# A change to a kernel

A Trainium2 kernel in raw Bass. Each change is traced through the code before it is run; then its result is given, and at the end why.

## The inputs

From the reference program:

~~~python
D_MODEL = 1024
BATCH = 1
SEQ = 256
DEPTH = 1
CHUNK = 64
D_CONV = D_MODEL
CONV_WIDTH = 31
SSM_EXPAND = 2
D_INNER = SSM_EXPAND * D_MODEL
HEAD_DIM = 64
N_SSM_HEADS = D_INNER // HEAD_DIM
D_STATE = 128
N_GROUPS = 4
SSM_CONV_WIDTH = 4
D_XBC = D_INNER + 2 * N_GROUPS * D_STATE
D_FF = ((8 * D_MODEL // 3 + 255) // 256) * 256
IN_COLS = 2 * D_CONV + D_INNER + D_XBC + N_SSM_HEADS + 2 * D_MODEL
NORM_EPS = 1e-6
LN_EPS = 1e-5
DEPTH_2 = 2
N_MIXERS = 2
A_HEADS = 8
A_DK = 128
A_DV = 128
A_CONV = 5
A_W = A_HEADS * A_DK
A_VW = A_HEADS * A_DV
A_CONV_CH = 2 * A_W + A_VW
A_IN = 2 * A_W + 2 * A_VW + 4 * A_HEADS
B_HEADS = 4
B_DK = 128
B_DV = 256
B_RANK = 16
B_TAU = 16.0
B_KW = B_HEADS * B_DK
B_VW = B_HEADS * B_DV
B_IN = 2 * B_KW + 2 * B_VW + 2 * B_RANK
D_FF_2 = 4 * D_MODEL
DEEPNORM_ALPHA = (2 * DEPTH_2) ** 0.25
DEEPNORM_BETA = (8 * DEPTH_2) ** -0.25
RMS_EPS = 1e-6
N_A_LAYERS = (DEPTH_2 + 1) // 2
N_B_LAYERS = DEPTH_2 // 2
F32 = jnp.float32
def setup_inputs(seed=0):
    out = dict(first_inputs(seed))
    for name, value in second_inputs(seed + 1).items():
        if name != "x":
            out[name + "_2"] = value
    return out
def setup_inputs(seed=0):
    import zlib
    import numpy as np
    out = dict(_drawn_inputs(seed))
    spreads = {}
    factors = {'b_ada_mix': 5.066,
     'conv_dw_b': 8.0,
     'conv_ln_w': 3.951,
     'conv_ln_b': 8.0,
     'ssm_conv_b': 8.0,
     'd_skip': 8.0,
     'ssm_norm_w': 2.867,
     'b_ada_ffn': 4.08,
     'a_norm_g_2': 8.0,
     'b_gate_b_2': 5.967,
     'b_norm_g_2': 8.0}
    for name, (base, spread) in spreads.items():
        noise = np.random.default_rng([zlib.crc32(name.encode()), seed]).standard_normal(out[name].shape)
        drawn = base * np.exp(spread * noise) if base else spread * noise
        out[name] = __import__('jax').numpy.asarray(drawn.astype(out[name].dtype))
    for name, factor in factors.items():
        out[name] = (out[name] * factor).astype(out[name].dtype)
    return out
~~~

## The kernel

This version passes the check below. Parts that the changes do not touch are left out, as marked.

~~~python
import math
from contextlib import ExitStack
import concourse.bass as bass
from concourse import mybir
F32 = mybir.dt.float32
F32R = mybir.dt.float32r
I32 = mybir.dt.int32
ALU = mybir.AluOpType
ACT = mybir.ActivationFunctionType
P = 128
T = 256
NT = T // P
D = 1024
DT = D // P
# ... lines 15 to 17 left out
NH = 32
# ... lines 19 to 27 left out
B_HEADS = 4
# ... lines 29 to 31 left out
def ds(a, n):
    return bass.ds(a, n)
class Chain:
    def __init__(self, eng, sem):
        self.eng, self.sem, self.n, self.off = eng, sem, 0, 0
    def link(self, ins):
        self.tick(ins)
        self.wait()
    def tick(self, ins):
        ins.then_inc(self.sem, 1)
        self.n += 1
    def wait(self, back=0):
        self.eng.wait_ge(self.sem, self.n - back + self.off)
    def loop(self, j, per, times):
        self.start, self.per, self.times = self.n, per, times
        self.off = j * per
    def done(self):
        assert self.n - self.start == self.per, (self.n - self.start, self.per)
        self.n, self.off = self.start + self.per * self.times, 0
class Section:
    def __init__(self, name, src, nb, kts=(KT,), lo="vector"):
        self.name, self.src, self.nb, self.kts = name, src, nb, list(kts)
        self.lo = lo
        self.flat = False
        self.chunks = len(self.kts)
def program(nc, a, out):
# ... lines 58 to 96 left out
    SEC = {s.name: s for s in SECS}
    for k in ("conv_b", "conv_a", "xbc", "z", "g", "conv_out", "ssm_out", "w_out", "ffn_in", "a_qkv"):
        SEC[k].flat = True
# ... lines 100 to 106 left out
    before = None
    for s in SECS:
        s.pos, s.ada = [], []
        s.g0, s.w0, s.t0, s.o0 = len(order), w, t, o
# ... lines 111 to 121 left out
        before = s
    before.next = None
# ... lines 124 to 151 left out
    with ExitStack() as ctx:
        TILE = T * 4
        base = (nc.sbuf_base + 63) // 64 * 64
        def at(name, tile, shape, dt=F32):
            return nc.alloc_sbuf_tensor_at(name, shape, dt, offset=base + int(tile * TILE))
        def psum(name, shape):
            return ctx.enter_context(nc.psum_tensor(name, shape, F32))
        def sem(name):
            return ctx.enter_context(nc.semaphore(name))
# ... lines 161 to 163 left out
        X = at("X", 64, [P, DT, T])
        H = at("H", 72, [P, DT, T])
        HH = at("HH", 80, [P, DT, T], F32R)
        HL = at("HL", 88, [P, DT, T], F32R)
        maskf = at("maskf", 96, [P, 3 * P])
        maskb = at("maskb", 97.5, [P, 3 * P])
        slo = at("slo", 99, [P, 2 * P])
        suo = at("suo", 100, [P, 2 * P])
        ident = at("ident", 101, [P, P])
        ones = maskf[:, P:2 * P]
# ... lines 174 to 189 left out
        def ar(name, tile, shape, dt=F32):
            return at(name, AR + tile, shape, dt)
# ... lines 192 to 195 left out
        XBC = ar("XBC", 22, [P, 24, T])
# ... lines 197 to 207 left out
        ADAG = ar("ADAG", 54, [P, D])
# ... lines 209 to 219 left out
        acc = psum("acc", [P, 4, 512])
        pm = psum("pm", [P, 4, 512])
# ... lines 222 to 226 left out
        acc_free = sem("acc_free")
        vchain, achain, gchain = sem("vchain"), sem("achain"), sem("gchain")
# ... lines 229 to 234 left out
        n_xc, n_mean, n_sq, n_sum, n_std, n_t, n_hh, n_hl = (sem(f"norm_{k}") for k in
                                                   ("xc", "mean", "sq", "sum", "std", "t", "hh", "hl"))
        ln_ok, full_ok, conv_ok, o_ok = sem("ln_ok"), sem("full_ok"), sem("conv_ok"), sem("o_ok")
# ... lines 238 to 242 left out
        def param(name, ap, n):
            prow[name] = sum(r[1] for r in rows)
            rows.append((ap, n))
# ... lines 246 to 251 left out
        param("conv_ln_w", vec(a["conv_ln_w"][0]), 8)
        param("conv_ln_b", vec(a["conv_ln_b"][0]), 8)
        param("conv_dw_b", vec(a["conv_dw_b"][0]), 8)
        param("ssm_conv_b", vec(a["ssm_conv_b"][0]), 24)
        param("ssm_norm_w", vec(a["ssm_norm_w"][0]), 16)
        param("norm_ffn_w", vec(a["norm_ffn_w"][0]), 8)
        param("final_norm_w", vec(a["final_norm_w"]), 8)
        param("ssm_conv_w", a["ssm_conv_w"][0].rearrange("w (t p) -> (w t) p", p=P), SW * 24)
        param("conv_dw_w", a["conv_dw_w"][0].rearrange("w (t p) -> (w t) p", p=P), CW * DT)
# ... lines 261 to 267 stand in the diff
        NPT = -(-NPAR // P)
        assert NPT <= 6
        def pc(name, i, n=1):
            return par[:, ds(i + prow[name], n)]
        pieces, r0 = [], 0
        for ap, n in rows:
            done = 0
            while done < n:
# ... lines 276 to 287 left out
        def _(sp):
# ... lines 289 to 298 left out
            def load_ada(n):
# ... lines 300 to 302 left out
                dst = raw[:, gb % 4].rearrange("p k c -> p (k c)")
                if b >= 8:
                    dst = dst.rearrange("p (k c) -> p k c", k=2)
# ... lines 306 to 329 left out
        def split_hi(act, s, b, u, h):
# ... lines 331 to 337 left out
        def split_lo(v, s, b, u, h):
# ... lines 339 to 346 left out
        def split_section(eng, split, s, evac, chain=None, per=0, extra=None):
            ahead = s.hi_ahead if split is split_hi else s.lo_done
            next_ahead = s.next and s.next.name != "ffn_in" and (split is split_hi or s.next.ahead)
            if split and not ahead:
                if split is split_lo:
                    eng.wait_ge(raw_used, 2 * s.w0)
                for h in range(2):
                    split(eng, s, 0, 0, h)
            def body(b, u, last, j):
                for h in range(2):
                    if split and not last:
                        split(eng, s, b + 1, u + 1, h)
                    elif split and next_ahead:
                        split(eng, s.next, 0, 0, h)
                if evac and (u + 1) % s.chunks == 0:
                    for h in range(2):
                        evac(b, u, h, j)
                if extra:
                    extra(b)
            over_blocks(eng, s, body, chain, per)
# ... lines 367 to 399 left out
        def pe_section(pe, s, rhs, tok_major=False, free=None, ready=None, after=None):
            pe.wait_ge(acc_free, s.o0 + 4)
            block_ = pe_block(pe, s, rhs, tok_major, free, ready)
            def body(b, u, last, j):
                block_(b, u, last, j)
                if after:
                    after(b)
            over_blocks(pe, s, body)
# ... lines 408 to 468 left out
        HN = {"mix": 0, "ffn": 1, "final": 2, "gdn": 3, "ln1_0": 4, "ln2_0": 5, "gla": 6, "ln1_1": 7, "ln2_1": 8}
        FULL = {"mix": 0, "final": 1, "ln1_0": 2, "ln2_0": 3, "ln1_1": 4}
# ... lines 471 to 491 left out
        def norm_act(act, name, shift, dst=None, between=None):
# ... lines 493 to 517 left out
        def inv_sqrt(act, dst, x, size, eps, done):
            act.activation(dst, x, ACT.Ln, bias=sc[:, eps:eps + 1], scale=1.0 / size).then_inc(ln_ok, 1)
            ln_count[0] += 1
            act.wait_ge(ln_ok, ln_count[0])
            act.activation(dst, dst, ACT.Exp, scale=-0.5).then_inc(done, 1)
        ln_count = [0]
        def norm_dve(v, name, scale, shift, between=None):
# ... lines 525 to 559 left out
        SQX = ar("SQX", 72, [P, DT, T])
# ... lines 561 to 564 left out
        QKV, ZA = GB[:, 0:24], GB[:, 24:32]
# ... lines 566 to 583 left out
        DX = [at(f"DX{u}", 46 + 16 * u, [P, 4, P]) for u in range(2)]
# ... lines 585 to 587 left out
        KX = [ar(f"KX{u}", 70 - 48 * u, [P, 4, P]) for u in range(2)]
        VN = [ar(f"VN{u}", 84 + 4 * u, [P, 2, 4, P]) for u in range(2)]
        HR = ar("HR", 72, [P, DT, T])
        M2 = [ar(f"M2{u}", 2 * u, [P, 4 * P]) for u in range(2)]
# ... lines 592 to 609 stand in the diff
        ws3 = ar("ws3", 93, [P, DT, NH])
        dt_in = sem("dt_in")
        dt_p, sp_x, sp_e = sem("dt_p"), sem("sp_x"), sem("sp_e")
        ez = sem("ez")
# ... lines 614 to 624 left out
        hid_lo = sem("hid_lo")
# ... lines 626 to 628 left out
        l2_sq, l2_sum, l2_std = (sem(k) for k in ("l2_sq", "l2_sum", "l2_std"))
# ... lines 630 to 632 left out
        vt_p, vt_ok, kk_p, kq_p, at_ok, kx_ok, qd_ok, dx_ok, am_ok, id_ok = (sem(k) for k in (
            "vt_p", "vt_ok", "kk_p", "kq_p", "at_ok", "kx_ok", "qd_ok", "dx_ok", "am_ok", "id_ok"))
        p_p, ps_ok, v_p, vw_p, xy_ok, xz_ok, m2_ok = (sem(k) for k in (
            "p_p", "ps_ok", "v_p", "vw_p", "xy_ok", "xz_ok", "m2_ok"))
# ... lines 637 to 646 stand in the diff
        bet = small("bet", 2 * 16)[:].rearrange("p (t c) -> p t c", t=NT)
        gd = small("gd", 2 * 16)[:].rearrange("p (t c) -> p t c", t=NT)
        XA, ab_, nb = small("XA", 32), small("ab_", 16), small("nb", 16)
        EV = {"xbc": 0, "ffn_in": 24, "a_qkv": 46, "mlp1_0": 70, "mlp1_1": 102}
        def y_bank(q):
            return (acc[:, 3] if q % 2 else pm[:, 2])[:, 0:T]
        def bank(u, i):
            return (pm if u else acc)[:, i]
# ... lines 655 to 664 left out
        def ffn_in_pe(pe):
            s = SEC["ffn_in"]
            def free(b, u, h, j):
# ... lines 668 to 670 left out
                else:
                    pe.wait_ge(acc_free, 4 * m + s.o0 + 2 * h + 2)
# ... lines 673 to 679 left out
            pe_section(pe, s, hrhs, free=free, after=rest_sums3, ready=(lambda k: pe.wait_ge(n_hh, 8 * HN["ffn"] + k + 1),
                                                                lambda k: pe.wait_ge(n_hl, 8 * HN["ffn"] + k + 1)))
        @block.gpsimd
        def _(pool):
            c = Chain(pool, gchain)
            c.link(pool.memset(ident[:], 0.0))
            c.link(pool.affine_select(out=ident[:].bitcast(F32R), in_=ident[:], compare_op=ALU.not_equal, fill=1.0, base=0,
                                      pattern=[[-1, P]], channel_multiplier=1))
            pool.nop().then_inc(masks, 1)
            def tri(ap, cm, step, base_):
                c.link(pool.affine_select(out=ap.bitcast(F32R), in_=ap, compare_op=ALU.is_ge, fill=0.0, base=base_,
                                          pattern=[[step, P]], channel_multiplier=cm))
# ... lines 692 to 710 left out
            for lv in range(7):
                b = 1 << lv
                n_ = P // (2 * b)
                for d in range(2):
# ... lines 715 to 718 left out
                    c.link(pool.affine_select(out=v, in_=v, compare_op=ALU.is_ge, fill=0.0, base=-lo_,
                                              pattern=[[-2 * b, n_], [0, b]], channel_multiplier=1))
                    c.link(pool.affine_select(out=v, in_=v, compare_op=ALU.is_ge, fill=0.0, base=hi_,
                                              pattern=[[2 * b, n_], [0, b]], channel_multiplier=-1))
                c.link(pool.tensor_tensor(gm[:, lv], lm[:, 0], lm[:, 1], ALU.add))
            c.link(pool.memset(on128[:], 1.0 / P))
            pool.nop().then_inc(mask2, 1)
            lo_section(SEC["a_qkv"])
            lo_section(SEC["a_z"])
            for g in range(2):
                for lv in range(7):
                    for u in range(2):
# ... lines 731 to 735 left out
                            pool.wait_ge(xy_ok, 12 * g + u + 1)
                        mask = gm[:, lv]
                        mask = bass.AP(tensor=mask.tensor, offset=mask.offset, ap=[mask.ap[0], [0, 4], [1, P]])
# ... lines 739 to 768 stand in the diff
            c = Chain(act, achain)
            for ap, p0, i, m in pieces:
                act.dma_start(PRW[p0:p0 + m, i, :], ap).then_inc(par_in, 16)
            act.dma_start(dtb[:, 0:NH], bcast(a["dt_bias"][0], NH)).then_inc(dt_in, 16)
            act.dma_start(dtb[:, NH:], bcast(a["a_log"][0], NH)).then_inc(dt_in, 16)
            act.dma_start(dsk[:, 0:NH], bcast(a["d_skip"][0], NH)).then_inc(dt_in, 16)
            act.dma_start(gab[:, 0:16], bcast(a["a_dt_bias_2"][0].rearrange("d h -> (d h)"), 16)).then_inc(dt_in, 16)
            act.dma_start(gab[:, 16:32], bcast(a["a_alog_2"][0].rearrange("d h -> (d h)"), 16)).then_inc(dt_in, 16)
            for w_, src, off in ((ws1, w_in, OFF_DT), (ws2, a_in, A_BA), (ws3, b_in, B_GL)):
                act.dma_start(w_[:], src.rearrange("(k p) c -> p k c", p=P)[:, :, off:off + NH]).then_inc(dt_in, 16)
# ... lines 779 to 783 left out
            act.activation(cs[:], pc("c", 0, 8), ACT.Silu).then_inc(silu_c, 1)
            norm_act(act, "mix", mod_col(0))
            def o_hi(i):
                act.wait_ge(o_ok, i + 1)
                act.activation(HH[:], H[:], ACT.Copy).then_inc(n_hh, 8)
            def conv_b(b, u, h, j):
                tile_done(act, SEC["conv_b"], b, h)
                act.activation(G[:, ds(2 * b + h, 1)], acc[:, out_slot(SEC["conv_b"], u, h), 0:T], ACT.Sigmoid)\
                   .then_inc(acc_free, 1)
            split_section(act, split_hi, SEC["conv_b"], conv_b)
            def a_more(b):
                if b == 0:
                    act.preload_act_table_set("natural_log_exp_and_others")
                    act.wait_ge(dt_in, 16 * 8)
                    act.activation(dtb[:, NH:], dtb[:, NH:], ACT.Exp).then_inc(ez, 1)
                    act.activation(gab[:, 16:32], gab[:, 16:32], ACT.Exp).then_inc(ez, 1)
                elif b == 1:
                    act.wait_ge(sp_x, 1)
                    act.activation(spt[2][:], spt[1][:], ACT.Exp, scale=-1.0).then_inc(sp_e, 1)
            split_section(act, split_hi, SEC["conv_a"], None, extra=a_more)
            def conv_first(s, dst, w, bias):
                def evac(b, u, h, j):
                    tile_done(act, s, b, h)
                    act.activation(dst[:, ds(2 * b + h, 1)], acc[:, out_slot(s, u, h), 0:T], ACT.Identity,
                                   scale=pc(w[0], 2 * b + h + w[1]), bias=pc(bias, 2 * b + h) if bias else 0.0)\
# ... lines 809 to 814 left out
            split_section(act, split_hi, SEC["xbc"], conv_first(SEC["xbc"], XBC, ("ssm_conv_w", 3 * 24), "ssm_conv_b"),
                          extra=xbc_more)
# ... lines 817 to 992 left out
            def head_out(l, u):
                act.wait_ge(go_p, l + 1)
                o_ = bank(u, 1).rearrange("p (k t) -> p k t", k=2)
# ... lines 996 to 1014 left out
            for g in range(2):
# ... lines 1016 to 1036 left out
                for u in range(2):
                    act.wait_ge(vna_ok, 2 * g + u + 1)
                    for hh, h in enumerate(heads(2 * g + u)):
                        act.activation(VN[u][:, hh, 0], bank(u, 3)[:, hh * T:hh * T + P], ACT.Copy, scale=bet[:, 0, h:h + 1])
                        ins = act.activation(VN[u][:, hh, 3], bank(u, 3)[:, hh * T + P:hh * T + T], ACT.Copy,
                                             scale=bet[:, 1, 8 + h:9 + h])
# ... lines 1043 to 1057 left out
            def mlp(k):
                s = SEC[f"mlp1_{k}"]
                def relu(b, u, h, j):
                    q = (2 * u + h) % 4
                    tile_done(act, s, b, h)
                    act.wait_ge(hid_lo, 2 * b + 32 * k + h + 1)
                    act.activation(TMP[:, q], acc[:, out_slot(s, u, h), 0:T], ACT.Relu).then_inc(acc_free, 1)
                    act.wait_ge(acc_free, 2 * b + s.o0 + h + 5)
                    act.activation(HIDH[:, ds(2 * b + h, 1)], TMP[:, q], ACT.Square).then_inc(evac_a, 1)
                split_section(act, split_hi, s, relu)
# ... lines 1068 to 1080 stand in the diff
                               scale=P ** -0.5 if b < 2 else 1.0).then_inc(acc_free, 1)
            def b_v(b, u, h, j):
# ... lines 1083 to 1112 stand in the diff
            for q in range(4):
                act.wait_ge(ot_p, q + 1)
                act.activation(XOUT[:, q // 2, ds((q % 2) * 512, 512)], pm[:, q], ACT.Copy).then_inc(ot_ok, 1)
            for tk in range(NT):
# ... lines 1117 to 1119 left out
        def _(v):
# ... lines 1121 to 1129 left out
            def ada_step(dst, src, k, first, free):
                if first:
                    ins = v.tensor_scalar(dst, src, cs[:, k:k + 1], None, ALU.mult)
                else:
                    ins = v.scalar_tensor_tensor(dst, src, cs[:, k:k + 1], dst, ALU.mult, ALU.add)
# ... lines 1135 to 1144 left out
            v.nop().then_inc(ada_part, 1)
# ... lines 1146 to 1150 left out
            def o_lo(i, name):
                v.nop().then_inc(o_ok, 1)
                v.wait_ge(n_hh, 8 * HN[name] + 8)
                v.tensor_tensor(HL[:], H[:], HH[:].bitcast(F32), ALU.subtract).then_inc(n_hl, 8)
            c.link(v.memset(UP[:, :, 0:CW - 1], 0.0))
            def ada_rest(n):
# ... lines 1157 to 1164 left out
                else:
                    dst = ADA2B[:] if name == "w_ada_mix" else ADAG[:]
# ... lines 1167 to 1176 left out
            def softplus(n, x, dst):
                ax, e, s_, = spt[1][:, 0:x.shape[1]], spt[2][:, 0:x.shape[1]], spt[3][:, 0:x.shape[1]]
# ... lines 1179 to 1224 left out
            TAPS = [(i, w_) for tiles in ((0, 1, 2, 3), (4, 5), (6, 7)) for w_ in range(CW) for i in tiles]
# ... lines 1226 to 1242 left out
            def conv_rest(s, dst, w, shifts):
                def evac(b, u, h, j):
# ... lines 1245 to 1247 left out
                    for n, (tap, sh) in enumerate(shifts):
# ... lines 1249 to 1251 left out
                        ins = v.scalar_tensor_tensor(d_, x_, pc(w, i + 24 * tap), d_, ALU.mult, ALU.add)
# ... lines 1253 to 1504 left out
            for g in range(2):
                for u in range(2):
# ... lines 1507 to 1513 left out
                    for dst, e in ((DF, EF), (DB, EG)):
                        ins = v.tensor_tensor(dst[u][:].rearrange("p (a b) c -> p a b c", a=2),
# ... lines 1516 to 1552 left out
                for u in range(2):
                    l = 2 * g + u
                    v.wait_ge(r_p, l + 1)
                    for hh, h in enumerate(heads(l)):
                        v.scalar_tensor_tensor(RH[u][:, 2 * hh], bank(u, 0)[:, hh * T:hh * T + P], nb[:, h:h + 1],
                                               VT[:, 1, h * P:h * P + P], ALU.mult, ALU.add)
                        ins = v.scalar_tensor_tensor(RH[u][:, 2 * hh + 1], bank(u, 0)[:, hh * T + P:hh * T + T],
# ... lines 1560 to 1569 left out
            for l in range(2, 4):
                head_fin(l)
            v.wait_ge(raw_used, 2 * SEC["a_out"].w0)
            for h in range(2):
# ... lines 1574 to 1583 stand in the diff
            def mlp(k):
                s = SEC[f"mlp1_{k}"]
                if k == 0:
                    v.sem_inc(hid_lo, 4)
                def lo(b, u, h, j):
# ... lines 1589 to 1592 left out
                    v.tensor_tensor(HIDL[:, ds(i, 1)], TMQ[:, q], HIDH[:, ds(i, 1)].bitcast(F32), ALU.subtract)\
                     .then_inc(hid_lo, 1)
                split_section(v, split_lo, s, lo, c, 8)
                s2 = SEC[f"mlp2_{k}"]
                v.wait_ge(full_ok, 8 * FULL[f"ln1_{k}"] + 8)
# ... lines 1598 to 1664 stand in the diff
            mlp(1)
        @block.tensor
        def _(pe):
            pe.sem_inc(w_used, 4)
            pe.sem_inc(acc_free, 4)
# ... lines 1670 to 1682 left out
            def ada_sums(n, src, done, i0=0):
                for i in range(n):
                    m = pe.matmul(pm[:, 3, i:i + 1], src[:, i0 + i * P:i0 + i * P + P], ones[:, 0:1], start=True, stop=True)
                m.then_inc(done, 1)
# ... lines 1687 to 1689 left out
            def h_parts(name):
                return (lambda k: pe.wait_ge(n_hh, 8 * HN[name] + k + 1),
                        lambda k: pe.wait_ge(n_hl, 8 * HN[name] + k + 1))
# ... lines 1693 to 1868 left out
            def scores(l, u):
                if u:
                    pe.wait_ge(vt_ok, 4)
                if l >= 2:
                    pe.wait_ge(go_sq, l - 1)
                    pe.wait_ge(vn2, l - 1)
                    pe.wait_ge(rh_ok, l - 1)
                    pe.wait_ge(vn1, l - 1)
                for hh, h in enumerate(heads(l)):
                    for tk in range(NT):
                        m = pe.matmul(bank(u, hh)[:, tk * T:tk * T + T], QKV[:, 8 + h, tk * P:tk * P + P], QKV[:, 8 + h],
                                      start=True, stop=True)
                m.then_inc(kk_p, 1)
                if l >= 2:
                    pe.wait_ge(hr_ok, l - 1)
                for hh, h in enumerate(heads(l)):
                    for tk in range(NT):
                        m = pe.matmul(bank(u, 2 + hh)[:, tk * T:tk * T + T], QKV[:, 8 + h, tk * P:tk * P + P],
                                      with_row(h, tk), start=True, stop=True)
                m.then_inc(kq_p, 1)
# ... lines 1889 to 1900 left out
            def right(g, u, lv):
# ... lines 1902 to 1923 left out
            for g in range(2):
# ... lines 1925 to 1958 left out
                for u in range(2):
# ... lines 1960 to 1962 left out
                    for hh in range(2):
                        o_ = bank(u, 1)[:, hh * T:hh * T + P]
                        pe.matmul(o_, VN[u][:, hh, 0], DF[u][:, 2 * hh], start=True, stop=False)
                        pe.matmul(o_, VN[u][:, hh, 2], DB[u][:, 2 * hh], start=False, stop=False)
                        pe.matmul(o_, VNA[u][:, 2 * hh + 1], DX[u][:, 2 * hh + 1], start=False, stop=True)
                        o_ = bank(u, 1)[:, hh * T + P:hh * T + T]
                        pe.matmul(o_, VN[u][:, hh, 1], DF[u][:, 2 * hh + 1], start=True, stop=False)
                        pe.matmul(o_, VN[u][:, hh, 3], DB[u][:, 2 * hh + 1], start=False, stop=False)
                        m = pe.matmul(o_, VNA[u][:, 2 * hh], DX[u][:, 2 * hh], start=False, stop=True)
# ... lines 1972 to 1984 stand in the diff
                pe_section(pe, SEC[f"mlp1_{k}"], hrhs, ready=h_parts(f"ln1_{k}"))
                pe.wait_ge(hid_lo, 32 * k + 32 + 4)
# ... lines 1987 to 2032 stand in the diff
            pe.wait_ge(n_hh, 8 * HN["ln2_1"] + 8)
            for q in range(4):
                for i in range(4):
                    d_, tk = 4 * (q % 2) + i, q // 2
                    m = pe.transpose(pm[:, q, i * P:i * P + P], X[:, d_, tk * P:tk * P + P], ident[:])
# ... lines 2038 to 2057 left out
~~~

## The check

Each version is built for the chip and then run in the instruction-level simulator with its race detector on. The run must end, and the outputs must be finite and agree with the reference within bounds. A version can fail by a data race, a semaphore race, a deadlock, NaN or inf, wrong values, a read of memory that it has not written, or a refusal by the build. The simulator fills memory that was never written with NaN and refuses most reads of bytes that still belong to an earlier tile. The race detector takes semaphore waits and drains, with what follows from them, as order. Queue order serves between TensorE's matmuls and transposes, except in the row-tile case below; on another engine it does not order a compute instruction's write after an earlier compute instruction's read, whatever the distance. It also counts as data races, when nothing orders them, two engines on one PSUM bank and 32-partition quadrant, reads included; two matmuls from different row tiles of one tiling mode into one bank and quadrant; and two Pool instructions in which different Q7 cores both read or both write the same 16 partitions, the cores being counted from each operand's start partition. A wait on an engine's compute instruction covers its earlier compute instructions. Most reads of SBUF or PSUM bytes last written under another tensor's name are refused, padding included.

## Change 1, to the kernel above

~~~diff
--- before.py
+++ after.py
@@ -261,7 +261,6 @@
         param("a_conv", a["a_conv_2"][0].rearrange("w (t p) -> (w t) p", p=P), AW * 24)
         param("a_norm_g", a["a_norm_g_2"], 1)
         param("b_norm_g", vec(a["b_norm_g_2"][0]), 2)
-        param("gate_b", a["b_gate_b_2"][0].rearrange("d (t p) -> (d t) p", p=P), 8)
         for k in ("ln1_g", "ln1_b", "ln2_g", "ln2_b"):
             param(k, a[k + "_2"].rearrange("l (t p) -> (l t) p", p=P), 16)
         NPAR = sum(n for _, n in rows)
@@ -592,18 +591,18 @@
         QK2 = ar("QK2", 0, [P, 8, T])
         VT2 = ar("VT2", 8, [P, NT, D])
         RG = ar("RG", 16, [P, 8, T])
-        LA = ar("LA", 24, [P, 8, T])
-        LT = ar("LT", 32, [P, 8, T])
-        BS = ar("BS", 40, [P, 8, T])
-        onet = ar("onet", 48, [P, T])
-        gw = ar("gw", 49, [NH, 2, 512])
-        glt = ar("glt", 53, [NH, T])
-        BH = ar("BH", 54, [P, 2, T])
-        QKH = ar("QKH", 56, [P, 2, T])
-        VH = ar("VH", 58, [P, NT, T])
-        DD = ar("DD", 60, [P, 2, 2, T])
-        KQ = ar("KQ", 64, [P, 2, 2, T])
-        SS = ar("SS", 68, [P, NT, T])
+        LAH = ar("LAH", 24, [P, 4, 512], F32R)
+        LAL = ar("LAL", 32, [P, 4, 512], F32R)
+        LT = ar("LT", 40, [P, 4, 512])
+        LA = ar("LA", 48, [P, 4, 512])
+        GE = [ar(f"GE{u}", 40 + 4 * u, [P, 2, 2, T]) for u in range(2)]
+        RS = ar("RS", 48, [P, 4, T])
+        KQ = ar("KQ", 54, [P, 4, 2, T])
+        W67 = ar("W67", 64, [P, 2, 2, 2 * P], F32R)
+        SS = [ar(f"SS{u}", 68 + 2 * u, [P, NT, T]) for u in range(2)]
+        W05 = ar("W05", 84, [P, 3, 2, 2 * P], F32R)
+        gw = at("gw", 72, [NH + 1, 2, 512])
+        glt = at("glt", 76, [NH + 1, T])
         XOUT = ar("XOUT", 0, [P, NT, D])
         ws1 = ar("ws1", 91, [P, DT, NH])
         ws2 = ar("ws2", 92, [P, DT, NH])
@@ -637,10 +636,10 @@
         s1_p, vna_ok, vn1, r_p, rh_ok, s2_p, vn2, go_p, go_h, go_sq, hn_p, hr_ok, hn_t = (sem(k) for k in (
             "s1_p", "vna_ok", "vn1", "r_p", "rh_ok", "s2_p", "vn2", "go_p", "go_h", "go_sq", "hn_p", "hr_ok", "hn_t"))
         mod0_ok = sem("mod0_ok")
-        gz, gw_in, gl_p, gl_ok, lg_p, lt_ok, lt_e, bs_ok = (sem(k) for k in (
-            "gz", "gw_in", "gl_p", "gl_ok", "lg_p", "lt_ok", "lt_e", "bs_ok"))
-        st_ok, dd_ok, ee_ok, kq_ok, sc_p, s_ok, dg_p, dg_ok, bo_p, bo_ok = (sem(k) for k in (
-            "st_ok", "dd_ok", "ee_ok", "kq_ok", "sc_p", "s_ok", "dg_p", "dg_ok", "bo_p", "bo_ok"))
+        gz, gw_in, gl_p, gl_ok, lg_p, lt_e, la_ok, lh_ok, ll_ok, w_ok = (sem(k) for k in (
+            "gz", "gw_in", "gl_p", "gl_ok", "lg_p", "lt_e", "la_ok", "lh_ok", "ll_ok", "w_ok"))
+        gx_p, gx_ok, kq_ok, sc_p, s_ok, bo_p, bo_ok, hc_ok, hr2_ok = (sem(k) for k in (
+            "gx_p", "gx_ok", "kq_ok", "sc_p", "s_ok", "bo_p", "bo_ok", "hc_ok", "hr2_ok"))
         ot_p, ot_ok = sem("ot_p"), sem("ot_ok")
         cs = small("cs", 8)
         cum = small("cum", 2 * NH)
@@ -739,30 +738,30 @@
                         pool.tensor_tensor(AM[u][:, lv % 2].rearrange("p (s c) -> p s c", s=4), ATT[u][:], mask,
                                            ALU.mult).then_inc(am_ok, 1)
             norm_pool(pool, "ln1_0", par_col("ln1_b"), X)
+            c.link(pool.memset(gw[:], 0.0))
+            pool.memset(glt[NH:NH + 1, :], 1.0).then_inc(gz, 1)
+            def keep(v, cm, base_, pattern):
+                c.link(pool.affine_select(out=v, in_=v.bitcast(F32), compare_op=ALU.is_ge, fill=0.0, base=base_,
+                                          pattern=pattern, channel_multiplier=cm))
+            def sums_to(dst, lv, d):
+                b = 1 << lv
+                n_ = P // (2 * b)
+                c.link(pool.memset(dst.bitcast(F32), 1.0))
+                left, right = (dst.rearrange("p (n t b) -> p n t b", t=2, b=b)[:, :, side] for side in range(2))
+                keep(left, 1, -1 if d == 0 else 0, [[-2 * b, n_], [-1, b]])
+                keep(left, -1, b - 1, [[2 * b, n_], [0, b]])
+                keep(right, -1, b if d == 0 else b - 1, [[2 * b, n_], [1, b]])
+                keep(right, 1, -b, [[-2 * b, n_], [0, b]])
+            for lv in range(6):
+                for d in range(2):
+                    sums_to(W05[:, lv // 2, d, lv % 2 * P:lv % 2 * P + P], lv, d)
+            pool.wait_ge(hid_lo, 32 + 4)
+            for tk, sides in enumerate(((slo[:, 0:P], maskb[:, P:2 * P]), (maskf[:, 0:P], suo[:, 0:P]))):
+                for d in range(2):
+                    sums_to(W67[:, tk, d, 0:P], 6, d)
+                    c.link(pool.tensor_copy(W67[:, tk, d, P:], sides[d]))
+            pool.nop().then_inc(w_ok, 1)
             norm_pool(pool, "ln2_0", par_col("ln2_b"), X)
-            pool.wait_ge(n_hl, 8 * HN["ln2_0"] + 8)
-            pool.memset(gw[:], 0.0).then_inc(gz, 1)
-            pool.sem_inc(dd_ok, 1)
-            with pool.Fori(0, B_HEADS) as h:
-                c.loop(h, 0, B_HEADS)
-                for lv in range(8):
-                    b = 1 << lv
-                    nb = T // (2 * b)
-                    if lv == 0:
-                        pool.wait_ge(st_ok, h + 1)
-                    pool.wait_ge(kq_ok, 8 * h + lv + 1)
-                    def half(ap, side):
-                        return ap.rearrange("p (n t b) -> p n t b", n=nb, t=2)[:, :, side]
-                    def edge(ap, side, i):
-                        e = half(ap, side)[:, :, i:i + 1]
-                        return bass.AP(tensor=e.tensor, offset=e.offset, ap=[e.ap[0], [2 * b, nb], [0, b]])
-                    kd, qd = DD[:, lv % 2, 0], DD[:, lv % 2, 1]
-                    f, r = BH[:, 0], BH[:, 1]
-                    pool.tensor_tensor(half(kd, 0), edge(f, 0, b - 1), half(f, 0), ALU.subtract)
-                    pool.tensor_tensor(half(kd, 1), edge(r, 1, 0), half(r, 1), ALU.subtract)
-                    pool.tensor_tensor(half(qd, 0), half(r, 0), edge(r, 1, 0), ALU.subtract)
-                    pool.tensor_tensor(half(qd, 1), half(f, 1), edge(f, 0, b - 1), ALU.subtract).then_inc(dd_ok, 1)
-                c.done()
             norm_pool(pool, "ln1_1", par_col("ln1_b", 8), X)
         @block.scalar
         def _(act):
@@ -1068,13 +1067,10 @@
                 split_section(act, split_hi, SEC[f"mlp2_{k}"], None)
                 norm_act(act, f"ln2_{k}", par_col("ln2_b", 8 * k), X if k else None)
             mlp(0)
-            def l2_act(i, size):
-                act.preload_act_table_set("natural_log_exp_and_others")
-                act.wait_ge(l2_sum, i + 1)
-                inv_sqrt(act, SQX[:], acc[:].rearrange("p b (h t) -> p (b h) t", h=2), size, 0, l2_std)
             act.wait_ge(gz, 1)
             for d in range(2):
                 act.dma_start(gw[16 * d:16 * d + 16, d, :], a["b_gate_w2_2"][0, d]).then_inc(gw_in, 16)
+                act.dma_start(gw[NH:NH + 1, d, :], a["b_gate_b_2"][0, d:d + 1]).then_inc(gw_in, 16)
             def b_qk(b, u, h, j):
                 tile_done(act, SEC["b_qk"], b, h)
                 act.activation(QK2[:, ds(2 * b + h, 1)], acc[:, out_slot(SEC["b_qk"], u, h), 0:T], ACT.Copy,
@@ -1083,30 +1079,63 @@
                 tile_done(act, SEC["b_v"], b, 1)
                 act.activation(VT2[:, h, ds(b * COLS, COLS)], acc[:, out_slot(SEC["b_v"], u, h), 0:T], ACT.Copy)\
                    .then_inc(acc_free, 1)
-            split_section(act, split_hi, SEC["b_qk"], b_qk)
-            split_section(act, split_hi, SEC["b_v"], b_v)
+            def log_gate(q):
+                act.wait_ge(lg_p, q + 1)
+                act.activation(LT[:, q], pm[:, q], ACT.Abs).then_inc(lt_e, 1)
+                act.wait_ge(lt_e, 3 * q + 1)
+                act.activation(LT[:, q], LT[:, q], ACT.Exp, scale=-1.0).then_inc(lt_e, 1)
+                act.wait_ge(lt_e, 3 * q + 2)
+                act.activation(LT[:, q], LT[:, q], ACT.Ln, bias=1.0).then_inc(lt_e, 1)
+            def gate_hi(q):
+                act.wait_ge(la_ok, q + 1)
+                act.activation(LAH[:, q], LA[:, q], ACT.Copy).then_inc(lh_ok, 1)
+            def qk_more(b):
+                if b == 1:
+                    act.wait_ge(gl_p, 1)
+                    act.activation(glt[0:NH], pm[0:NH, 3, 0:T], ACT.Copy).then_inc(gl_ok, 1)
+                elif b == 3:
+                    act.preload_act_table_set("natural_log_exp_and_others")
+                    log_gate(0)
+            def v_more(b):
+                if b:
+                    gate_hi(b - 1)
+                if b < 3:
+                    log_gate(b + 1)
+                else:
+                    gate_hi(3)
+            split_section(act, split_hi, SEC["b_qk"], b_qk, extra=qk_more)
+            split_section(act, split_hi, SEC["b_v"], b_v, extra=v_more)
             split_section(act, split_hi, SEC["b_r"], table_evac(SEC["b_r"], RG, ACT.Silu))
-            act.wait_ge(gl_p, 1)
-            act.activation(glt[:], pm[0:NH, 2, 0:T], ACT.Copy).then_inc(gl_ok, 1)
-            act.wait_ge(lt_ok, 1)
-            act.activation(LT[:], LT[:], ACT.Exp, scale=-1.0).then_inc(lt_e, 1)
-            act.wait_ge(lt_e, 1)
-            act.activation(LT[:], LT[:], ACT.Ln, bias=1.0).then_inc(lt_e, 1)
-            act.sem_inc(ee_ok, 1)
-            with act.Fori(0, B_HEADS) as h:
-                act.wait_ge(bs_ok, 1)
-                act.wait_ge(kq_ok, 8 * h + 2)
-                act.wait_ge(dd_ok, 8 * h + 1)
+            def head_copy(h):
                 act.wait_ge(bo_p, h + 1)
-                act.activation(BH[:], BS[:].rearrange("p (d h) t -> p d h t", d=2)[:, :, ds(h, 1)], ACT.Copy)
-                act.activation(QKH[:, 1], QK2[:, ds(h, 1)], ACT.Copy)
-                act.activation(QKH[:, 0], QK2[:, ds(h + 4, 1)], ACT.Copy)
-                act.activation(VH[:], VT2[:, :, ds(h * T, T)], ACT.Copy).then_inc(st_ok, 1)
-                for lv in range(8):
-                    act.wait_ge(dd_ok, 8 * h + lv + 2)
-                    act.activation(DD[:, lv % 2], DD[:, lv % 2], ACT.Exp, scale=1.0 / 16).then_inc(ee_ok, 1)
-            l2_act(0, T)
-            o_hi(0)
+                o_ = pm[:, 2].rearrange("p (e t) -> p e t", e=2)
+                act.activation(H[:, 2 * h:2 * h + 2], o_, ACT.Copy).then_inc(hc_ok, 1)
+                act.activation(SQX[:, 2 * h:2 * h + 2], o_, ACT.Square).then_inc(bo_ok, 1)
+            def head_std(i):
+                act.wait_ge(l2_sum, 2 * i + 2)
+                inv_sqrt(act, RS[:, 2 * i:2 * i + 2], pm[:, 3].rearrange("p (e t) -> p e t", e=2), T, 0, l2_std)
+            def heads_hi(i):
+                act.wait_ge(hr2_ok, i + 1)
+                act.activation(HH[:, 4 * i:4 * i + 4], H[:, 4 * i:4 * i + 4], ACT.Copy).then_inc(n_hh, 4)
+            act.preload_act_table_set("natural_log_exp_and_others")
+            for g in range(4 * B_HEADS):
+                h, p = divmod(g, 4)
+                for tk in range(NT):
+                    act.wait_ge(gx_p, 2 * g + tk + 1)
+                    if g > 1:
+                        act.wait_ge(kq_ok, 2 * g - 2)
+                    act.activation(GE[g % 2][:, :, :, tk * P:tk * P + P].rearrange("p l d c -> p d l c"),
+                                   acc[:, 2 * (g % 2) + tk].rearrange("p (d l c) -> p d l c", d=2, l=2), ACT.Exp,
+                                   scale=1.0 / 16).then_inc(gx_ok, 1)
+                if h and p == 1:
+                    head_copy(h - 1)
+                elif h == 2 and p == 3:
+                    head_std(0)
+                elif h == 3 and p == 2:
+                    heads_hi(0)
+            head_copy(3)
+            head_std(1)
+            heads_hi(1)
             split_section(act, split_hi, SEC["b_out"], None)
             norm_act(act, "ln1_1", par_col("ln1_b", 8))
             mlp(1)
@@ -1574,10 +1603,6 @@
                 split_lo(v, SEC["a_out"], 0, 0, h)
             for u in range(2):
                 head_lo(2 + u)
-            def head_norm(i):
-                v.tensor_tensor(SQX[:], H[:], H[:], ALU.mult).then_inc(l2_sq, 1)
-                v.wait_ge(l2_std, i + 1)
-                c.link(v.tensor_tensor(H[:], H[:], SQX[:], ALU.mult))
             v.wait_ge(full_ok, 8 * FULL["final"] + 8)
             split_section(v, split_lo, SEC["a_out"], residual(SEC["a_out"], None))
             norm_dve(v, "ln1_0", par_col("ln1_g"), par_col("ln1_b"))
@@ -1598,67 +1623,95 @@
                 split_section(v, split_lo, s2, residual(s2, None))
                 norm_dve(v, f"ln2_{k}", par_col("ln2_g", 8 * k), par_col("ln2_b", 8 * k))
             mlp(0)
-            for name in ("b_qk", "b_v", "b_r"):
-                split_section(v, split_lo, SEC[name], None)
-            c.link(v.memset(onet[:], 1.0))
-            v.wait_ge(lg_p, 1)
-            for d in range(2):
-                for k in range(4):
-                    i = 4 * d + k
-                    c.tick(v.tensor_scalar(LA[:, i], acc[:, i // 2, (i % 2) * T:(i % 2) * T + T], pc("gate_b", i), None, ALU.add))
-            c.wait()
-            flat = "p k t -> p (k t)"
-            v.scalar_tensor_tensor(LT[:].rearrange(flat), LA[:].rearrange(flat), -1.0, LA[:].rearrange(flat),
-                                   ALU.mult, ALU.max).then_inc(lt_ok, 1)
-            v.wait_ge(lt_e, 2)
-            c.link(v.scalar_tensor_tensor(LA[:].rearrange(flat), LA[:].rearrange(flat), 0.0, LT[:].rearrange(flat),
-                                          ALU.min, ALU.subtract))
-            for i in range(8):
-                c.tick(v.tensor_tensor_scan(BS[:, i], onet[:], LA[:, i], 0.0, ALU.mult, ALU.add))
-            c.wait()
-            v.tensor_tensor(BS[:, 4:8], LA[:, 4:8], BS[:, 4:8], ALU.subtract).then_inc(bs_ok, 1)
-            v.sem_inc(kq_ok, 2)
-            v.sem_inc(s_ok, 4)
-            v.sem_inc(bo_ok, 2)
-            with v.Fori(0, B_HEADS) as h:
-                diag = SS[:, 0, 0:P]
-                diag = bass.AP(tensor=diag.tensor, offset=diag.offset, ap=[diag.ap[0], [T + P, 2], [1, P]])
-                cross = SS[:, 0, P:T]
-                cross = bass.AP(tensor=cross.tensor, offset=cross.offset, ap=[cross.ap[0], [P, 2], [1, P]])
+            def gate_log(q):
+                v.wait_ge(lt_e, 3 * q + 3)
+                v.scalar_tensor_tensor(LA[:, q], pm[:, q], 0.0, LT[:, q], ALU.min, ALU.subtract).then_inc(la_ok, 1)
+            def gate_lo(q):
+                v.wait_ge(lh_ok, q + 1)
+                v.tensor_tensor(LAL[:, q], LA[:, q], LAH[:, q].bitcast(F32), ALU.subtract).then_inc(ll_ok, 1)
+            def v_more(b):
+                gate_log(b)
+                if b > 1:
+                    gate_lo(b - 2)
+            def r_more(b):
+                if b < 2:
+                    gate_lo(b + 2)
+            split_section(v, split_lo, SEC["b_qk"], None)
+            split_section(v, split_lo, SEC["b_v"], None, extra=v_more)
+            split_section(v, split_lo, SEC["b_r"], None, extra=r_more)
+            def half_of(ap):
+                return bass.AP(tensor=ap.tensor, offset=ap.offset, ap=[ap.ap[0], [T + P, 2], [1, P]])
+            def decayed(g, i):
+                h, lv = g // 4, g % 4 * 2 + i
+                n, b = 2 * g + i, 1 << lv
+                if n >= 4:
+                    v.wait_ge(sc_p, 9 * ((n - 4) // 8) + (n - 4) % 8 + 2)
+                v.wait_ge(gx_ok, 2 * g + 2)
+                e_ = GE[g % 2][:, i]
+                def with_side(d, step):
+                    s_ = e_[:, d]
+                    return bass.AP(tensor=s_.tensor, offset=s_.offset, ap=[s_.ap[0], [2 * b, P // b], [step + b, 2], [1, b]])
+                def sides(ap):
+                    return ap.rearrange("p (n t b) -> p n t b", t=2, b=b)
+                if lv:
+                    v.tensor_tensor(sides(KQ[:, n % 4, 0]), with_side(0, T), sides(QK2[:, 4 + h]), ALU.mult)
+                v.tensor_tensor(sides(KQ[:, n % 4, 1]), with_side(1, -T), sides(QK2[:, h]), ALU.mult).then_inc(kq_ok, 1)
+            def take(g, i):
+                h, lv = g // 4, g % 4 * 2 + i
+                s_ = 9 * h + lv + 1
+                ss = SS[h % 2]
                 id2 = bass.AP(tensor=ident[:].tensor, offset=ident[:].offset, ap=[ident[:].ap[0], [0, 2], [1, P]])
-                v.wait_ge(dg_p, h + 1)
-                v.wait_ge(bo_p, h + 1)
-                v.scalar_tensor_tensor(diag, acc[:, 3, 0:T].rearrange("p (t c) -> p t c", t=2), 2.0, id2,
-                                       ALU.mult, ALU.mult).then_inc(dg_ok, 1)
-                def scores(lv):
-                    return pm[:, lv % 4, 0:T].rearrange("p (t c) -> p t c", t=2)
-                def take(lv):
+                def found(n):
+                    return pm[:, n % 2, 0:T].rearrange("p (t c) -> p t c", t=2)
+                if lv == 0:
+                    v.wait_ge(sc_p, s_)
+                    if h > 1:
+                        v.wait_ge(bo_p, h - 1)
+                    v.scalar_tensor_tensor(half_of(ss[:, 0, 0:P]), found(s_ - 1), 2.0, id2, ALU.mult, ALU.mult)\
+                     .then_inc(s_ok, 1)
+                v.wait_ge(sc_p, s_ + 1)
+                if lv < 7:
+                    v.wait_ge(s_ok, s_)
                     m = gm[:, lv]
                     mask = bass.AP(tensor=m.tensor, offset=m.offset, ap=[m.ap[0], [0, 2], [1, P]])
-                    v.copy_predicated(diag, mask.bitcast(I32), scores(lv)).then_inc(s_ok, 1)
-                for lv in range(8):
-                    v.wait_ge(ee_ok, 8 * h + lv + 2)
-                    if lv == 2:
-                        v.wait_ge(dg_ok, h + 1)
-                    if lv > 2:
-                        v.wait_ge(s_ok, 8 * h + lv + 2)
-                    v.wait_ge(sc_p, 8 * h + lv + 1)
-                    v.tensor_tensor(KQ[:, lv % 2], DD[:, lv % 2], QKH[:], ALU.mult).then_inc(kq_ok, 1)
-                    if lv >= 2:
-                        take(lv - 2)
-                v.wait_ge(s_ok, 8 * h + 6 + 4)
-                v.wait_ge(sc_p, 8 * h + 8 + 2)
-                v.tensor_copy(cross, scores(7)).then_inc(s_ok, 1)
-                take(6)
-                for e in range(2):
-                    v.wait_ge(bo_p, h + 2)
-                    v.tensor_copy(H[:, ds(2 * h + e, 1)], acc[:, e, 0:T]).then_inc(bo_ok, 1)
-            v.wait_ge(bo_ok, 8 + 2)
-            head_norm(0)
-            for k in range(8):
-                c.tick(v.scalar_tensor_tensor(H[:, k], H[:, k], pc("b_norm_g", k % 2), RG[:, k], ALU.mult, ALU.mult))
-            c.wait()
-            o_lo(0, "gla")
+                    v.copy_predicated(half_of(ss[:, 0, 0:P]), mask.bitcast(I32), found(s_)).then_inc(s_ok, 1)
+                else:
+                    cross = ss[:, 0, P:T]
+                    cross = bass.AP(tensor=cross.tensor, offset=cross.offset, ap=[cross.ap[0], [P, 2], [1, P]])
+                    v.tensor_copy(cross, found(s_)).then_inc(s_ok, 1)
+            def gated(h):
+                v.wait_ge(hc_ok, h + 1)
+                for k in (2 * h, 2 * h + 1):
+                    c.tick(v.scalar_tensor_tensor(H[:, k], H[:, k], pc("b_norm_g", k % 2), RG[:, k], ALU.mult, ALU.mult))
+            def normed(i):
+                c.wait()
+                v.wait_ge(l2_std, i + 1)
+                h4 = H[:, 4 * i:4 * i + 4].rearrange("p (h e) t -> p h e t", e=2)
+                r = RS[:, 2 * i]
+                r = bass.AP(tensor=r.tensor, offset=r.offset, ap=[r.ap[0], [T, 2], [0, 2], [1, T]])
+                v.tensor_tensor(h4, h4, r, ALU.mult).then_inc(hr2_ok, 1)
+            def heads_lo(i):
+                v.wait_ge(n_hh, 8 * HN["gla"] + 4 * i + 4)
+                v.wait_ge(hr2_ok, i + 1)
+                v.tensor_tensor(HL[:, 4 * i:4 * i + 4], H[:, 4 * i:4 * i + 4], HH[:, 4 * i:4 * i + 4].bitcast(F32),
+                                ALU.subtract).then_inc(n_hl, 4)
+            for g in range(4 * B_HEADS):
+                h, p = divmod(g, 4)
+                for i in range(2):
+                    decayed(g, i)
+                    if g:
+                        take(g - 1, i)
+                if h and p == 2:
+                    gated(h - 1)
+                if h == 3 and p == 1:
+                    normed(0)
+                elif h == 3 and p == 3:
+                    heads_lo(0)
+            for i in range(2):
+                take(15, i)
+            gated(3)
+            normed(1)
+            heads_lo(1)
             v.wait_ge(full_ok, 8 * FULL["ln2_0"] + 8)
             split_section(v, split_lo, SEC["b_out"], residual(SEC["b_out"], None))
             norm_dve(v, "ln1_1", par_col("ln1_g", 8), par_col("ln1_b", 8))
@@ -1972,13 +2025,6 @@
                     m.then_inc(go_p, 1)
                 for u in range(2):
                     head_sums(2 * g + u, u)
-            def l2_pe(i, tiles):
-                pe.wait_ge(l2_sq, i + 1)
-                for k in range(8):
-                    o_ = acc[:, k // 2, (k % 2) * T:(k % 2) * T + T]
-                    for m_ in range(tiles):
-                        m = pe.matmul(o_, ones, SQX[:, k // tiles * tiles + m_], start=m_ == 0, stop=m_ == tiles - 1)
-                m.then_inc(l2_sum, 1)
             pe_section(pe, SEC["a_out"], hrhs, ready=h_parts("gdn"))
             norm_pe(pe, "ln1_0")
             def mlp(k):
@@ -1987,46 +2033,79 @@
                 pe_section(pe, SEC[f"mlp2_{k}"], hidrhs)
                 norm_pe(pe, f"ln2_{k}")
             mlp(0)
-            pe_section(pe, SEC["b_qk"], hrhs, ready=h_parts("ln2_0"))
+            def gate_logits(b):
+                if b == 0:
+                    pe.wait_ge(full_ok, 8 * FULL["ln2_0"] + 8)
+                    for k in range(DT):
+                        m = pe.matmul(pm[0:NH, 3, 0:T], ws3[:, k], X[:, k], start=k == 0, stop=k == DT - 1)
+                    m.then_inc(gl_p, 1)
+                elif b == 2:
+                    pe.wait_ge(gl_ok, 1)
+                    pe.wait_ge(gw_in, 16 * 4)
+                    for tk in range(NT):
+                        for d in range(2):
+                            pe.matmul(pm[:, 2 * tk + d], glt[:, tk * P:tk * P + P], gw[:, d], start=True, stop=True)\
+                              .then_inc(lg_p, 1)
+            pe_section(pe, SEC["b_qk"], hrhs, ready=h_parts("ln2_0"), after=gate_logits)
             pe_section(pe, SEC["b_v"], hrhs, tok_major=True)
             pe_section(pe, SEC["b_r"], hrhs)
-            pe.wait_ge(full_ok, 8 * FULL["ln2_0"] + 8)
-            for k in range(DT):
-                m = pe.matmul(pm[0:NH, 2, 0:T], ws3[:, k], X[:, k], start=k == 0, stop=k == DT - 1)
-            m.then_inc(gl_p, 1)
-            pe.wait_ge(gl_ok, 1)
-            pe.wait_ge(gw_in, 16 * 2)
-            pe.wait_ge(acc_free, SEC["b_out"].o0 + 4)
-            for d in range(2):
-                for k in range(4):
-                    i = 4 * d + k
-                    m = pe.matmul(acc[:, i // 2, (i % 2) * T:(i % 2) * T + T], gw[:, d, k * P:k * P + P], glt[:],
-                                  start=True, stop=True)
-            m.then_inc(lg_p, 1)
-            pe.sem_inc(bo_p, 1)
-            pe.sem_inc(sc_p, 2)
-            pe.wait_ge(bs_ok, 1)
-            with pe.Fori(0, B_HEADS) as h:
-                pe.wait_ge(st_ok, h + 1)
-                pe.wait_ge(bo_ok, 2 * h + 2)
+            def exponents(g):
+                h, p = divmod(g, 4)
+                for tk in range(NT):
+                    if g > 1:
+                        pe.wait_ge(gx_ok, 2 * g - 4 + tk + 1)
+                    for d in range(2):
+                        o_ = acc[:, 2 * (g % 2) + tk, d * T:d * T + T]
+                        w_ = W05[:, p, d] if p < 3 else W67[:, tk, d]
+                        pe.matmul(o_, LAH[:, 2 * tk + d, h * P:h * P + P], w_, start=True, stop=False)
+                        m = pe.matmul(o_, LAL[:, 2 * tk + d, h * P:h * P + P], w_, start=False, stop=True)
+                    m.then_inc(gx_p, 1)
+            def scores(s_, k_, q_, across_):
+                if s_ > 1:
+                    pe.wait_ge(s_ok, s_ - 1)
                 for tk in range(NT):
                     tc = slice(tk * P, tk * P + P)
-                    m = pe.matmul(acc[:, 3, tc], QKH[:, 0, tc], QKH[:, 1, tc], start=True, stop=True)
-                m.then_inc(dg_p, 1)
-                for lv in range(8):
-                    pe.wait_ge(kq_ok, 8 * h + lv + 3)
-                    pe.wait_ge(s_ok, 8 * h + lv + 1)
-                    for tk in range(NT):
-                        tc = slice(tk * P, tk * P + P)
-                        rc = tc if lv < 7 else slice((1 - tk) * P, (1 - tk) * P + P)
-                        m = pe.matmul(pm[:, lv % 4, tc], KQ[:, lv % 2, 0, tc], KQ[:, lv % 2, 1, rc], start=True, stop=True)
-                    m.then_inc(sc_p, 1)
-                pe.wait_ge(s_ok, 8 * h + 8 + 4)
+                    rc = slice((1 - tk) * P, (1 - tk) * P + P) if across_ else tc
+                    m = pe.matmul(pm[:, s_ % 2, tc], k_[:, tc], q_[:, rc], start=True, stop=True)
+                m.then_inc(sc_p, 1)
+            def values(h):
+                pe.wait_ge(s_ok, 9 * h + 9)
+                if h:
+                    pe.wait_ge(bo_ok, h)
                 for e in range(2):
                     for tk in range(NT):
-                        m = pe.matmul(acc[:, e, 0:T], VH[:, tk, e * P:e * P + P], SS[:, tk], start=tk == 0, stop=tk == 1)
+                        m = pe.matmul(pm[:, 2, e * T:e * T + T], VT2[:, tk, h * T + e * P:h * T + e * P + P], SS[h % 2][:, tk],
+                                      start=tk == 0, stop=tk == 1)
                 m.then_inc(bo_p, 1)
-            l2_pe(0, 2)
+            def value_sums(h):
+                pe.wait_ge(bo_ok, h + 1)
+                if h == 2:
+                    pe.wait_ge(l2_std, 1)
+                for e in range(2):
+                    m = pe.matmul(pm[:, 3, h % 2 * T:h % 2 * T + T], ones, SQX[:, 2 * h + e], start=e == 0, stop=e == 1)
+                m.then_inc(l2_sum, 1)
+            pe.wait_ge(ll_ok, 4)
+            pe.wait_ge(w_ok, 1)
+            pe.wait_ge(acc_free, SEC["b_out"].o0 + 4)
+            exponents(0)
+            exponents(1)
+            for g in range(4 * B_HEADS):
+                h, p = divmod(g, 4)
+                if p == 0:
+                    scores(9 * h, QK2[:, 4 + h], QK2[:, h], False)
+                for i in range(2):
+                    n = 2 * g + i
+                    pe.wait_ge(kq_ok, n + 1)
+                    scores(9 * h + 2 * p + i + 1, KQ[:, n % 4, 0] if 2 * p + i else QK2[:, 4 + h], KQ[:, n % 4, 1], 2 * p + i == 7)
+                if g < 14:
+                    exponents(g + 2)
+                if h and p == 0:
+                    values(h - 1)
+                elif h and p == 2:
+                    value_sums(h - 1)
+            values(3)
+            value_sums(3)
+            pe.wait_ge(gx_ok, 32)
             pe_section(pe, SEC["b_out"], hrhs, ready=h_parts("gla"))
             norm_pe(pe, "ln1_1")
             mlp(1)
~~~

### Trace

1. The diff, hunk by hunk.
- The param `gate_b` is removed.
- New arena tensors: `LAH` 24–32, `LAL` 32–40, `LT` 40–48, `LA` 48–56, `GE` 40–48, `RS` 48–52, `KQ` 54–62, `W67` 64–68, `SS` 68–72, `W05` 84–90. `gw` and `glt` move to absolute tiles 72–77, inside `H` (72–80), with 33 partitions.
- Semaphores are renamed and added.
- Pool: memset of `gw` and `glt[32]`, masks `W05` and `W67`, `w_ok`; the `DD` loop goes.
- Act: `l2_act` removed; bias row DMA into `gw[32]`.
- Act: `log_gate`, `gate_hi`, Exp from `acc` into `GE`, `head_copy` (`pm[:, 2]`), `head_std` (`pm[:, 3]`), `heads_hi`.
- Vector: `head_norm` removed; `gate_log`, `gate_lo`, `decayed`, `take`, `gated`, `normed`, `heads_lo`.
- PE: `l2_pe` removed; `gate_logits`, `exponents`, `scores`, `values`, `value_sums`.

2. `gw` and `glt` over `H`. Pool's `memset(gw[:], 0.0)` follows only `norm_pool(pool, "ln1_0", ...)`. The old guard `pool.wait_ge(n_hl, 8 * HN["ln2_0"] + 8)` is removed. Do the norms `ln1_0` or `ln2_0` still use `H` at that time? Their bodies and `norm_pool` are left out, so this stays open. Later `head_copy(0)` writes `H[:, 0:2]` over `gw`. It waits `bo_p`, and PE's gate matmuls precede `values(0)` on the PE queue, so that overwrite is ordered.

3. Act's DMAs into `gw` wait `gz >= 1`, which comes from the `glt` memset issued after the linked `gw` memset. Four DMAs give 64, and PE waits `gw_in, 16 * 4`. The counts agree.

4. Mask storage. `W67` at 64–68 waits `hid_lo >= 36`. `W05` at 84–90 lies over the old `VN` bytes and is written after the `ln1_0` Pool step. The tiles of `TMP`, `TMQ`, `HIDH` and `HIDL` are left out, so overlap with the MLP cannot be tested.

5. Mask values. Forward, left half, column 2bn+i: partitions j with 2bn+i+1 ≤ j ≤ 2bn+b−1, the sum after the key up to the edge. Right half: 2bn+b ≤ j ≤ 2bn+b+i. These match the old `edge(f) − f` and `f − edge(f)`. For d=1 the left is inclusive and the right is strict, which fits the old backward differences. Level 7 takes `slo`, `maskb`, `maskf` and `suo`, whose contents are left out. The `keep` views are 3-D with two-pair patterns, and `memset` goes through an F32 view before the F32R selects.

6. Gate path on `pm`. PE writes `pm[0:32, 3]` at b=0, and act copies it after `gl_p`. At b=2 PE waits `gl_ok` and writes `pm[:, 0..3]`, `lg_p` 1..4, with K=33 and N=512. Is act's read of `pm[:, q]` concurrent with vector's? `gate_log` waits `lt_e >= 3q+3`, after the Abs. Banks differ per q. `gate_hi` waits `la_ok`, `gate_lo` waits `lh_ok`. PE waits `ll_ok >= 4`, which covers every read of `pm`, `LT` and `LA`. This assumes four blocks per section, which fits `ds(2 * b + h, 1)` over 8 tiles.

7. Reuse by name. `GE` over `LT`: the Exp waits `gx_p`, which follows `ll_ok >= 4`. `KQ` at 54–56 over `LA` follows `gx_ok`, and `RS` over `LA` follows `l2_sum`. Each is written under its own name before its first read, except `KQ[:, n%4, 0]` at lv=0, where PE takes `QK2[:, 4 + h]` instead. Is dropping the decay there right? At b=1 the left range j ≥ 2n+1, j ≤ 2n is empty for d=0, and the right range is empty for d=1, so the factor is 1.

8. `exponents` and `acc`. Trip g uses banks 2(g%2)+tk. At g=2, tk=0 PE waits `gx_ok >= 1`, act's read of bank 0 from g=0. At g=15, tk=1 it waits 28, the read from g=13, tk=1. The two d groups in one bank run one after the other, so the second `start` clears only the bits of a finished group. Act's `GE` write at g=2 waits `kq_ok >= 2`, both `decayed(0, i)`. At g=15 it waits 28, the end of g=13. `pe.wait_ge(gx_ok, 32)` frees `acc` for `b_out`.

9. `KQ` slots. For n=4 the wait is `sc_p >= 2`: score index 1 (n=0) gives count 2. For n=12: 9·1+0+2 = 11, and n=8 is score index 10, count 11. For n=31: 27+3+2 = 32, and n=27 is index 31. The slot is released each time.

10. Scores in `pm[:, 0/1]`. Score s waits `s_ok >= s−1`, the take of score s−2 in the same bank, since the take of score j gives count j+1. `take` waits `sc_p >= s_+1` before reading `found(s_)`. The diagonal chain waits `s_ok >= s_`, and the cross copy writes disjoint blocks. The `SS` rewrite at h>1 waits `bo_p >= h−1`, which is `values(h−2)`. `values(h)` waits `s_ok >= 9h+9`. Each take has one PSUM input.

11. Deadlock? Vector order is decayed(0,0), (0,1), (1,0), take(0,0), (1,1), take(0,1). PE order is s0, s1, s2, and s2 needs `s_ok >= 1` from take(0,0). Before it, decayed(1,0) needs `gx_ok >= 4`, from `exponents(1)`, already issued. At g=4, s9 needs `s_ok >= 8`, from take(3,0), which follows decayed(4,0). That needs `gx_ok >= 10` (`exponents(4)`, issued at g=2) and `sc_p >= 6`. Both are met. `values(0)` needs take(3,1), which follows decayed(4,1) and needs `sc_p >= 9`, also met.

12. Side steps in the loop. `head_copy(0)` at act g=5 needs `values(0)` from PE g=4, after `exponents(6)`; act's Exp of g=5 is earlier and free. `head_std(0)` at act g=11 needs `value_sums(1)` from PE g=10. PE g=10 needs `gx_ok` only up to 22, `bo_ok >= 2` from act g=9, and vector's decayed(10) and take(9), so no cycle forms. `normed(0)` at vector g=13 and `heads_hi(0)` at act g=14 follow in order.

13. Banks 2 and 3. `values(h)` waits `bo_ok >= h`, the Square, which covers the earlier Copy. `value_sums(2)` waits `l2_std >= 1`, and `value_sums(3)` follows it on PE. `head_std(1)` waits `l2_sum >= 4`. The removed `l2_act(0)` waited `l2_sum >= 1`, so the count starts at zero; other users are not among the printed lines.

14. `H`, `HH`, `HL`, `SQX`. `gated` waits `hc_ok`; `normed` does `c.wait()`; `heads_lo` waits `n_hh` and `hr2_ok`. The increments 4+4 give the 8 that `h_parts("gla")` needs. The `HH` and `HL` overwrites follow `bo_p`, which covers the `b_r` matmuls. The removed `o_lo(0)`/`o_hi(0)` used `o_ok` from index 0, a pair dropped together. `SQX` writes follow `bo_p`.

15. Forecast. No printed line shows a certain fault: counts, banks and names close in steps 3 and 6–14. The open risks are the early `gw` memset over `H` (step 2), the mask storage (step 4) and F32R producer rules in the build. The riskiest printed access, act's rewrite of `GE`, is closed by `act.wait_ge(kq_ok, 2 * g - 2)`. A pass is the likelier outcome, with a data race on `gw` next.

Verdict before the run: it passes the check (chance of passing: 57 in 100).

### Result

The version failed with a data race.

~~~text
RaceCondition: Serialization hazard (Pool instruction with Q7 core 0 writing SBUF partitions 32-47 then Pool instruction with Q7 core 2 writing SBUF partitions 32-47): the earlier instruction is Pool instruction #217 and engine Pool is only synchronized with Pool instructions through #216 when the current instruction issues; two Q7 cores both reading, or both writing, the same 16 SBUF partitions at the same time can corrupt data and hang the Pool engine (seen on trn2 hardware). Make the Pool engine wait for the earlier instruction's completion before it issues the current one.
Earlier instruction:
I-1333 :  PL Memset wait:S[gchain]>=79 out=[dt.float32@glt_732_set+8192:[[256, 1], [1, 256]]] mode=Const constant=1065353216  update:S[gz]++1
Current instruction:
I-1334 :  PL Memset out=[dt.float32@W05_730_set:[[1536, 128], [1, 128]]] mode=Const constant=1065353216  update:S[gchain]++1
~~~

## Trying a fix

The message names two Pool instructions. The earlier, #217, is `pool.memset(glt[NH:NH + 1, :], 1.0)`. Its operand starts at partition 32, so Q7 core 0 serves partitions 32-47. The current one is the first `memset` in `sums_to`, on `W05`. It starts at partition 0, so core 2 serves 32-47. Its wait would have to cover #217, but the `glt` memset only raises `gz`, for act; `c.link` is not used, and Pool is synchronized only through #216, the linked `gw` memset (`gchain>=79`, the earlier line's own wait). The change set this off by issuing the partition-32 memset unwaited before full-height Pool work. A repair can make Pool wait for that memset. Its completion already raises `gz` to 1, so one wait on it suffices. Every other printed Pool operand added by the change starts at partition 0.

~~~diff
--- before.py
+++ after.py
@@ -741,4 +741,5 @@
             c.link(pool.memset(gw[:], 0.0))
             pool.memset(glt[NH:NH + 1, :], 1.0).then_inc(gz, 1)
+            pool.wait_ge(gz, 1)
             def keep(v, cm, base_, pattern):
                 c.link(pool.affine_select(out=v, in_=v.bitcast(F32), compare_op=ALU.is_ge, fill=0.0, base=base_,
~~~

The wait holds the `W05` memset until the one-row memset has completed, so the two cores no longer meet on partitions 32-47. `gz` keeps its single increment and act's wait is unchanged; no cycle forms, since the memset needs nothing further. The main risk is a fault that the stop hid: `gw` and `glt` lie over `H`, and whether `ln2_0` touches `H` rests on left-out lines. Mask storage is a smaller risk. Chance of passing: 64 in 100.

The patched version passed the check.

The pass confirms that the missing order after the `glt` memset was the fault that stopped the run; the patched version was not run on a chip. `pool.wait_ge(gz, 1)` cures it with a real wait on that memset's completion. It gives up only the overlap of that memset with the first `W05` memset. The risk named for `H` rested on left-out lines, and the check raised nothing there.

## Why change 1 failed

The deciding rule comes from the check's description: different Q7 cores must not both read or both write one group of 16 partitions unsynchronized, even at different bytes of different tensors. Before the change the last printed unlinked Pool memset, on `gw`, started at partition 0, and `pool.wait_ge(st_ok, h + 1)` stood before the next Pool compute instruction.

The message reports corruption and hangs on trn2. The Trainium skill, "GPSIMD Engine Reference", says that consecutive Pool instructions are no barrier between cores.

The trace in hindsight. Step 3 reached the faulty line but followed only its consumer: "`gz >= 1`, which comes from the `glt` memset issued after the linked `gw` memset". It never looked at the next Pool instruction. Step 5 checked the mask memset for its values and dtype views only. Neither asked whether two successive Pool writes to different tensors need an order. Step 15, "No printed line shows a certain fault", is false, and so is the verdict of a pass.

Three printed facts showed the fault: `NH = 32` as the start partition, the missing `c.link` among linked neighbours, and the check's rule on counting cores.

The second suspicion, the early `gw` memset over `H` (step 2), stands unchanged in the patched version, where the check raised nothing. The semaphore counts in steps 8 to 12 recount correctly.

To carry over. When a change brings together Pool compute instructions whose operands start at different partitions, or takes away a wait between them, map the Q7 cores of each operand from its start partition. Where different cores both read or both write the same 16 partitions, the later instruction needs a wait that covers the earlier one, or an explicit drain between them. A completion increment that only another engine waits on does not by itself hold back the next Pool instruction.
